# A change to a kernel

A Trainium2 kernel in raw Bass. Each change is traced through the code before it is run; then its result is given, and at the end why.

## The inputs

From the reference program:

~~~python
D_MODEL = 1024
BATCH = 1
SEQ = 256
DEPTH = 1
HEAD_DIM = 64
DIL_GROUPS = ((128, 1), (512, 4), (2048, 16))
DIL_HEADS_PER_GROUP = 4
DIL_HEADS = DIL_HEADS_PER_GROUP * len(DIL_GROUPS)
DIL_OUT = DIL_HEADS_PER_GROUP * HEAD_DIM
SB_HEADS = 8
SB_OUT = SB_HEADS * HEAD_DIM
ROPE_THETA = 500000.0
ROPE_DIMS = HEAD_DIM // 4
Q_BLOCK = 128
N_EXPERTS = 32
TOP_K = 4
D_EXPERT = D_MODEL
SWIGLU_ALPHA = 1.702
SWIGLU_LIMIT = 7.0
MOE_BLOCK = 256
NORM_EPS = 1e-6
NEG_INF = -1e30
IN_COLS = 3 * DIL_HEADS * HEAD_DIM + 3 * SB_HEADS * HEAD_DIM + 2 * D_MODEL
kernel_name = "hybrid_dilated_stickbreaking_moe_layer"
_drawn_inputs = setup_inputs
def setup_inputs(seed: int = 0) -> dict:
    key = jax.random.key(seed)
    ks = jax.random.split(key, 24)
    def normal(k, shape, scale):
        return jax.random.normal(k, shape, jnp.float32) * scale
    L, D, E, F = DEPTH, D_MODEL, N_EXPERTS, D_EXPERT
    positions = (jnp.arange(SEQ, dtype=jnp.int32)[None, :]
                 + jax.random.randint(ks[2], (BATCH, 1), 0, 4096, dtype=jnp.int32))
    return {
        "x": normal(ks[0], (BATCH, SEQ, D), 1.0),
        "c": normal(ks[1], (BATCH, D), 1.0),
        "positions": positions,
        "ada_w": normal(ks[3], (L, D, 6 * D), D ** -0.5),
        "ada_b": normal(ks[4], (L, 6 * D), 0.01),
        "norm_mix_pre": 1.0 + normal(ks[5], (L, D), 0.05),
        "norm_mix_post": 1.0 + normal(ks[6], (L, D), 0.05),
        "norm_ffn_pre": 1.0 + normal(ks[7], (L, D), 0.05),
        "norm_ffn_post": 1.0 + normal(ks[8], (L, D), 0.05),
        "w_in": normal(ks[9], (L, D, IN_COLS), D ** -0.5),
        "w_branch_a": normal(ks[10], (L, DIL_OUT, D), DIL_OUT ** -0.5),
        "w_branch_b": normal(ks[11], (L, SB_OUT, D), SB_OUT ** -0.5),
        "w_out": normal(ks[12], (L, D, D), D ** -0.5),
        "w_router": normal(ks[13], (L, D, E), D ** -0.5),
        "b_router": normal(ks[14], (L, E), 0.01),
        "w_up": normal(ks[15], (L, E, D, 2 * F), D ** -0.5),
        "b_up": normal(ks[16], (L, E, 2 * F), 0.01),
        "w_down": normal(ks[17], (L, E, F, D), F ** -0.5),
        "b_down": normal(ks[18], (L, E, D), 0.01),
    }
def setup_inputs(seed=0):
    import zlib
    import numpy as np
    out = dict(_drawn_inputs(seed))
    spreads = {}
    factors = {'b_up': 8.0, 'b_down': 8.0}
    for name, (base, spread) in spreads.items():
        noise = np.random.default_rng([zlib.crc32(name.encode()), seed]).standard_normal(out[name].shape)
        drawn = base * np.exp(spread * noise) if base else spread * noise
        out[name] = __import__('jax').numpy.asarray(drawn.astype(out[name].dtype))
    for name, factor in factors.items():
        out[name] = (out[name] * factor).astype(out[name].dtype)
    return out
~~~

## The kernel

This version passes the check below. Parts that the changes do not touch are left out, as marked.

~~~python
from contextlib import ExitStack
import numpy as np
import concourse.bass as bass
from concourse import mybir
ALU = mybir.AluOpType
ACT = mybir.ActivationFunctionType
F32 = mybir.dt.float32
I32 = mybir.dt.int32
AX_X = mybir.AxisListType.X
ds = bass.ds
P = 128
D = 1024
KT = D // P
T = 256
TT = T // P
HD = 64
NG, SLOTS = 3, 4
DIL_W = NG * SLOTS * HD
SB_H = 8
SB_W = SB_H * HD
QA, KA, VA = 0, DIL_W, 2 * DIL_W
QB = 3 * DIL_W
KB, VB = QB + SB_W, QB + 2 * SB_W
GA = QB + 3 * SB_W
GB = GA + D
HALF = 8
E = 32
TOPK = 4
F = 1024
FT = F // P
LIMIT, ALPHA = 7.0, 1.702
EPS = 1e-6
SCALE = HD ** -0.5
NEG = -1e30
CW = 512
RING = 6
PASSES = [[(4, 0)], [(2, 0)], [(2, 0), (4, 64)], [(1, 0)],
          [(1, 0), (4, 128)], [(1, 0), (2, 128)], [(1, 0), (1, 128)]]
CLASS_FROM = [33, 65, 97, 129, 161, 193]
NC = len(PASSES)
HALVES = [1, 1, 1, 1, 2, 2, 2]
TURN_BANKS = [[6], [4], [4, 5], [4, 6], [4, 5, 6], [4, 5, 6], [4, 5, 6, 7]]
GATHER_BANKS = [(5, 7), (6, 7), (7, 6), (5, 7), (4, 5), (4, 5), (4, 5)]
EXTRA_BANKS = (4, 5, 6, 4)
DOWN_BANKS = [[[4]], [[5]], [[4], [5]], [[4, 6]], [[4, 5], [6]], [[4, 5], [6]], [[4, 5], [6, 7]]]
MAX_U, MAX_T, MAX_D = 8, 4, 4
TRI = 384
def up_units(k):
    out = []
    for h in range(HALVES[k]):
        bank = 4
        for p, (G, _) in enumerate(PASSES[k]):
            each = 2 * F // HALVES[k] // G
            w = min(CW, each)
            for j in range(each // w):
                cols_ = [h * F + g * each + j * CW for g in range(G)]
                out.append((h, p, bank, w, cols_, h * each // 2 + j * CW // 2))
                bank += 1
    return out
def down_tiles(k, p):
    G = PASSES[k][p][0]
    parts = HALVES[k]
    each = KT // parts // G
    place = {}
    for h in range(parts):
        for g in range(G):
            for r in range(each):
                place[h * (KT // parts) + g * each + r] = (h * each + r, g)
    return [place[i] for i in range(FT)]
C_ID = 0
C_EPS = C_ID + P
C_SEL = C_EPS + 1
C_FREQ = C_SEL + 1
C_FIRST = C_FREQ + HALF
C_ONE, C_LE, C_GE, C_ST, C_NG, C_IOTA = (C_FIRST + i * P for i in range(6))
C_MASK = C_IOTA + T
C_I32 = C_MASK + NG * P + NG * T
C_I64 = C_I32 + P
C_STACK = C_I64 + P
C_W = C_STACK + E
R_ADAB, R_G = 0, 48
R_C = R_G + 4 * KT
R_N = R_C + KT
# ... lines 84 to 93 left out
    at = C_MASK
    for tt in range(TT):
# ... lines 96 to 108 left out
def two_pi_parts():
    a = np.float32(6.28125)
    b = np.float32(np.round((2 * np.pi - float(a)) * 2.0 ** 20) / 2.0 ** 20)
    return float(a), float(b), float(np.float32(2 * np.pi - float(a) - float(b)))
class Units:
    def __init__(self, full, free):
        self.full, self.free, self.count, self.place = full, free, [0] * 8, {}
    def add(self, name, bank):
        self.place[name] = (bank, self.count[bank])
        self.count[bank] += 1
    def bank(self, name):
        return self.place[name][0]
    def wait_free(self, eng, name):
        b, n = self.place[name]
        if not isinstance(n, int) or n > 0:
            eng.wait_ge(self.free[b], n)
    def wait_full(self, eng, name):
        b, n = self.place[name]
        eng.wait_ge(self.full[b], n + 1)
    def wait_read(self, eng, name):
        b, n = self.place[name]
        eng.wait_ge(self.free[b], n + 1)
def layer_kernel(nc, a, out):
    ctx = ExitStack()
    with ctx:
        def sb(name, width, dt=F32, rows=P):
            return ctx.enter_context(nc.sbuf_tensor(name, [rows, width], dt))
        def sem(name):
            return ctx.enter_context(nc.semaphore(name))
# ... lines 138 to 140 left out
        hT = sb("hT", KT * T)
# ... lines 142 to 144 left out
        grow = sb("grow", D)
        b_down_sb = sb("b_down_sb", D, rows=E)
# ... lines 147 to 151 left out
        small = sb("small", 96)
# ... lines 153 to 164 left out
        def slot(g):
            s = g % RING
            return ring[:, s * KT * CW:(s + 1) * KT * CW]
        def chunk(g, width=CW, kt=KT):
            return slot(g)[:, 0:kt * width].rearrange("p (k n) -> p k n", k=kt)
# ... lines 170 to 172 left out
        def region(at, shape):
            n = int(np.prod(shape))
            v = arena[:, at:at + n]
            if len(shape) == 2:
                v = v.rearrange("p (x y) -> p x y", x=shape[0])
            elif len(shape) == 3:
                v = v.rearrange("p (x y z) -> p x y z", x=shape[0], y=shape[1])
            return v
# ... lines 181 to 189 left out
        brw = region(2048, (4, T))
        h2 = region(8192, (TT, D))
        XT = region(2048, (KT, T))
        hid = region(4096, (2, F))
        hidT = region(6144, (2, F))
        Y = hid
        S = region(10240, (TT, T))
        Sg = region(10752, (2, TT * P))
        GT = region(11264, (2, T))
        GTg = {4: hT[:, 0:4 * T].rearrange("p (g t) -> p g t", g=4),
               2: hT[:, 4 * T:6 * T].rearrange("p (g t) -> p g t", g=2)}
        xw = region(11776, (8, T))
        pick = yaT[:, :].rearrange("p (c m) -> p c m", c=4)
        lg = region(13824, (8, TT * E))
        posm = region(14336, (TT, E + 1))
        gate = region(14336 + 2 * (E + 1), (TT, E + 1))
        top = region(14336 + 4 * (E + 1), (TT, 8))
        posm2 = region(14336 + 4 * (E + 1) + 16, (TT, E + 1))
        posm64 = region(0, (TT, E + 1))
        gT = region(14592, (T,))
        lpT = region(10240, (T,))
        row2 = region(4096, (D,))
        def junk(tt):
            return arena[:, 8192 + tt * D:8192 + (tt + 1) * D]
        diag1 = hT[:, 0:D]
        diag2 = region(2048, (D,))
        psum = ctx.enter_context(nc.psum_tensor("psum", [P, 8 * 512], F32))
        ps = [psum[:, b * 512:(b + 1) * 512] for b in range(8)]
        bank_full = [sem(f"bank_full{b}") for b in range(8)]
        bank_free = [sem(f"bank_free{b}") for b in range(8)]
        slot_full = [sem(f"slot_full{s}") for s in range(RING)]
        ld_cst, ld_rows, ld_x, ld_pos, ld_small = map(sem, (
            "ld_cst", "ld_rows", "ld_x", "ld_pos", "ld_small"))
        xn_ready, ec_ready, silu_ready, ang_ready, rope_ready = map(sem, (
            "xn_ready", "ec_ready", "silu_ready", "ang_ready", "rope_ready"))
        rot_done, pick_ready, sb_na, sb_e, sb_ln = map(sem, (
            "rot_done", "pick_ready", "sb_na", "sb_e", "sb_ln"))
        sb_sp, sb_l, sb_w, dl_max, dl_exp = map(sem, (
            "sb_sp", "sb_l", "sb_w", "dl_max", "dl_exp"))
        dl_p, sig_ready, merged_ready, diag_ready, x1_ready = map(sem, (
            "dl_p", "sig_ready", "merged_ready", "diag_ready", "x1_ready"))
        x1n_ready, sel_ready, lexp_ready, lmax_ready, gate_ready = map(sem, (
            "x1n_ready", "sel_ready", "lexp_ready", "lmax_ready", "gate_ready"))
        cls_ready, s_ready, g_ready, sg_ready = map(sem, (
            "cls_ready", "s_ready", "g_ready", "sg_ready"))
        m_ready, act_ready, acc_done, out_ready, stored = map(sem, (
            "m_ready", "act_ready", "acc_done", "out_ready", "stored"))
        rms_ready, sq_ready = map(sem, (
            "rms_ready", "sq_ready"))
        up_full, up_read, dn_full, dn_read, ht_full, ht_read, gt_full, gt_read, xg_full, xg_read = map(sem, (
            "up_full", "up_read", "dn_full", "dn_read", "ht_full", "ht_read", "gt_full", "gt_read",
            "xg_full", "xg_read"))
        up_tile = [sem(f"up_tile{i}") for i in range(KT)]
        dn_tile = [sem(f"dn_tile{i}") for i in range(FT // 2)]
        up_used, dn_used, gt_zero = sem("up_used"), sem("dn_used"), sem("gt_zero")
        xe_full, xe_read = sem("xe_full"), sem("xe_read")
        chain = sem("chain")
        front = []
        where = {}
        def add_chunk(name, src, kt=KT, width=CW):
            where[name] = len(front)
            front.append((src.rearrange("(k p) n -> p k n", p=P), kt, width))
        ada = a["ada_w"][0]
        w_in = a["w_in"][0]
        for m in range(4):
            add_chunk(f"ada{m}", ada[:, m * CW:(m + 1) * CW])
        for name, c0 in (("sbq", QB), ("sbk", KB), ("sbv", VB), ("qk0", 0), ("qk1", CW), ("qk2", 2 * CW), ("va0", VA)):
            add_chunk(name, w_in[:, c0:c0 + CW])
        add_chunk("va1", w_in[:, VA + CW:VA + DIL_W], KT, DIL_W - CW)
        for m in range(4):
# ... lines 260 to 268 left out
        NF = len(front)
        un = Units(bank_full, bank_free)
# ... lines 271 to 302 left out
        for dh in range(2):
# ... lines 304 to 328 left out
        def up_weights(kk):
            return slot(NF + kk // 2)[:, kk % 2 * 2 * F:(kk % 2 + 1) * 2 * F]
        def down_weights(kk):
            return slot(NF + 4 + kk // 4)[:, kk % 4 * D:(kk % 4 + 1) * D]
        def by_class(eng, cls, body, tag, root):
            only = [eng.engine]
            nc.br_cmp(cls, 0, f"{tag}_near", f"{tag}_rare1", "IS_EQ", engines=only)
            for k in range(1, NC):
                nc.switch_bb(f"{tag}_rare{k}", parent=root)
                if k < NC - 1:
                    nc.br_cmp(cls, k, f"{tag}_far{k}", f"{tag}_rare{k + 1}", "IS_EQ", engines=only)
                else:
                    nc.br(f"{tag}_far{k}", engines=only)
            with nc.body(f"{tag}_near", parent=root, valid_engines=only):
                body(0)
                nc.br(f"{tag}_done", engines=only)
            nc.switch_bb(f"{tag}_done", parent=root)
            def others():
                for k in range(1, NC):
                    with nc.body(f"{tag}_far{k}", parent=root, valid_engines=only):
                        body(k)
                        nc.br(f"{tag}_done", engines=only)
                    yield k
            return others()
# ... lines 353 to 369 left out
        def _(sp):
            rows = small_rows
            for r, name, count in ((R_C, "c", KT), (R_ADAB, "ada_b", 48), (R_G, "norm_mix_pre", KT),
                                   (R_G + KT, "norm_mix_post", KT), (R_G + 2 * KT, "norm_ffn_pre", KT),
                                   (R_G + 3 * KT, "norm_ffn_post", KT)):
                sp.dma_start(rows[r:r + count, :], a[name][0].rearrange("(k p) -> k p", p=P)).then_inc(ld_rows, 16)
            sp.dma_start(cst[:, 0:C_FIRST], a["cst"][:, 0:C_FIRST]).then_inc(ld_cst, 16)
            sp.dma_start(x3, a["x"][0].rearrange("(t p) d -> p t d", p=P)).then_inc(ld_x, 16)
            for g, (src, kt, width) in enumerate(front):
                if g >= RING:
                    sp.wait_ge(*released[names[g - RING]])
                sp.dma_start(chunk(g, width, kt), src).then_inc(slot_full[g % RING], 16)
            def up_load(e, kk):
                src = a["w_up"][0][ds(e, 1), kk * P:(kk + 1) * P, :]
                sp.dma_start(up_weights(kk), src.rearrange("e p n -> p (e n)")).then_inc(up_tile[kk], 16)
            def down_load(e, j):
                to = slot(NF + 4 + j // 2)[:, j % 2 * 2 * D:(j % 2 + 1) * 2 * D].rearrange("p (k n) -> p k n", k=2)
                src = a["w_down"][0][ds(e, 1), j * 2 * P:(j + 1) * 2 * P, :]
                sp.dma_start(to, src.rearrange("e (k p) n -> p (e k) n", p=P)).then_inc(dn_tile[j], 16)
            for kk in range(KT):
                if kk % 2 == 0:
                    sp.wait_ge(*released[names[NF + kk // 2 - RING]])
                up_load(0, kk)
            for j in range(FT // 2):
                if j % 2 == 0:
                    sp.wait_ge(*released[names[NF + 4 + j // 2 - RING]])
                down_load(0, j)
            with sp.Fori(1, E) as e:
                for kk in range(KT):
                    if kk < KT - 2:
                        sp.wait_ge(up_used, (KT - 2) * e - (KT - 2) + kk + 1)
                    elif kk == KT - 2:
                        sp.wait_ge(up_full, MAX_U * e)
                    up_load(e, kk)
                for j in range(FT // 2):
                    if j < FT // 2 - 1:
                        sp.wait_ge(dn_used, (FT // 2 - 1) * e - (FT // 2 - 1) + j + 1)
                    else:
                        sp.wait_ge(dn_full, MAX_D * e)
                    down_load(e, j)
            for tt in range(TT):
                sp.wait_ge(out_ready, 2 * (tt + 1))
                sp.dma_start(out[0, tt * P:(tt + 1) * P, :], xn3[:, tt, :]).then_inc(stored, 16)
            sp.wait_ge(stored, 16 * TT)
        @block.tensor
        def _(pe):
            def arrived(name):
                g = where[name]
                pe.wait_ge(slot_full[g % RING], 16 * (g // RING + 1))
                return g
            def fill(name, steps):
                un.wait_free(pe, name)
                for s in steps:
                    ins = pe.matmul(s[0], s[1], s[2], start=s[3], stop=s[4], skip_group_check=True)
                ins.then_inc(bank_full[un.bank(name)], 1)
            def turn(name, pairs):
                un.wait_free(pe, name)
                for o, i_, idn in pairs:
                    ins = pe.transpose(o, i_, idn)
                ins.then_inc(bank_full[un.bank(name)], 1)
            def bank(name):
                return ps[un.bank(name)]
            def tok_unit(name, w, tt, width=CW, col=0, last=True, first=True):
                o = bank(name)[:, col:col + width]
                return [(o, hT3[:, k, tt * P:(tt + 1) * P], w[:, k, 0:width], k == 0, k == KT - 1) for k in range(KT)]
            def chan_unit(name, w, m0):
                r = []
                for m in range(2):
                    c0 = (m0 + m) * P
                    r += [(bank(name)[:, m * T:(m + 1) * T], w[:, k, c0:c0 + P], hT3[:, k, :], k == 0, k == KT - 1)
                          for k in range(KT)]
                return r
            def ada_part(unit, ms, rows_sb):
                def rows(m):
                    name = f"ar{m}"
                    w = chunk(arrived(f"ada{m}"))
                    fill(name, [(bank(name)[32 * (k % 4):32 * (k % 4) + 32, :], silu_rep[:, k * 32:(k + 1) * 32],
                                 w[:, k, :], k < 4, k >= 4) for k in range(KT)])
                def columns(n, m):
                    un.wait_read(pe, f"ar{m}")
                    if n == 0:
                        un.wait_free(pe, unit)
                    for q in range(4):
                        ins = pe.matmul(bank(unit)[:, 4 * n + q:4 * n + q + 1],
                                        rows_sb[:, m % 2 * CW + q * P:m % 2 * CW + (q + 1) * P],
                                        cst[:, C_SEL:C_SEL + 1], start=True, stop=True, skip_group_check=True)
                    return ins
                pe.wait_ge(silu_ready, 1)
                for n, m in enumerate(ms):
                    rows(m)
                    if n:
                        columns(n - 1, ms[n - 1])
                columns(len(ms) - 1, ms[-1]).then_inc(bank_full[un.bank(unit)], 1)
            pe.wait_ge(ld_cst, 16)
            pe.wait_ge(ld_rows, 96)
# ... lines 465 to 472 left out
            for n in ("sbq", "sbk"):
                g = arrived(n)
                for m in range(2):
                    steps = chan_unit(f"{n}{m}", chunk(g), 2 * m)
                    if n == "sbq" and m == 0:
                        un.wait_free(pe, "sbq0")
                        for k in range(KT - 1):
                            if k % 2 == 0:
                                un.wait_read(pe, f"hT{k // 2}")
                            pe.matmul(steps[k][0], steps[k][1], steps[k][2], start=k == 0, stop=False,
                                      skip_group_check=True)
# ... lines 484 to 489 left out
            def sb_head(h):
                r = slice(h % 2 * HD, h % 2 * HD + HD)
                return sbT[r, h // 2, :], sbT[r, 4 + h // 2, :]
            def sb_scores(h):
                if h == 0:
                    for n in ("sbv0", "sbv1"):
                        un.wait_read(pe, n)
                q, k = sb_head(h)
                z = bank(f"z{h}")
                fill(f"z{h}", [(z[:, 0:T], k[:, 0:P], q, True, True),
                               (z[:, T:TRI], k[:, P:T], q[:, P:T], True, True)])
            def sb_sums(h):
                pe.wait_ge(sb_sp, h + 1)
                sp_ = sbw[:, 6 + h % 2, :]
                c = bank(f"c{h}")
                fill(f"c{h}", [(c[:, 0:T], tri_ge, sp_[:, 0:T], True, False),
                               (c[:, P:T], ones, sp_[:, T:TRI], False, True),
                               (c[:, T:TRI], tri_ge, sp_[:, T:TRI], True, True)])
            def sb_out(h):
                pe.wait_ge(sb_w, h + 1)
                w = sbw[:, 4 + h % 2, :]
                v = [vtok[:, tt, DIL_W + h * HD:DIL_W + (h + 1) * HD] for tt in range(TT)]
                name = f"sbo{h // 2}"
                if h % 2 == 0:
                    un.wait_free(pe, name)
                o = bank(name)[h % 2 * HD:h % 2 * HD + HD, :]
                pe.matmul(o[:, 0:T], v[0], w[:, 0:T], start=True, stop=False, skip_group_check=True)
                ins = pe.matmul(o[:, P:T], v[1], w[:, T:TRI], start=False, stop=True, skip_group_check=True)
                if h % 2:
                    ins.then_inc(bank_full[un.bank(name)], 1)
# ... lines 520 to 541 left out
            def gate_unit(n):
                cname = f"gate{n // 2}"
                g = arrived(cname)
                fill(f"g{n}", chan_unit(f"g{n}", chunk(g), 2 * (n % 2)))
            def dil_head(i, g):
                h = g * SLOTS + i
                r = slice(h % 2 * HD, h % 2 * HD + HD)
                return qkT[r, h // 2, :], qkT[r, 6 + h // 2, :]
# ... lines 550 to 586 left out
            for m in range(KT):
                b = bank(f"br{m}")
                fill(f"br{m}", [(b[:, 0:T], wa[:, k, m * P:(m + 1) * P],
                                        yaT[:, k * T:(k + 1) * T], k == 0, k == 1) for k in range(2)] +
                            [(b[:, T:2 * T], wb[:, k, m * P:(m + 1) * P],
                              ybT[:, k * T:(k + 1) * T], k == 0, k == 3) for k in range(4)])
            def y_unit(tt, dh):
                w = chunk(arrived(f"wo{dh}"))
                n = f"y{tt}{dh}"
                fill(n, [(bank(n)[:, :], merged[:, k, tt * P:(tt + 1) * P], w[:, k, :], k == 0, k == KT - 1)
                         for k in range(KT)])
# ... lines 598 to 600 left out
            ada_part("ada_b", range(4, 10), grow)
            def spread(unit, n, dg, half):
                pe.wait_ge(diag_ready, n)
                fill(unit, [(bank(unit)[:, :], ones, dg[:, half * 512:(half + 1) * 512], True, True)])
# ... lines 605 to 622 left out
            def turn_back(tt):
                for hf in range(2):
                    n = f"hb{tt}{hf}"
                    turn(n, [(bank(n)[:, k * P:(k + 1) * P], hT3[:, 4 * hf + k, tt * P:(tt + 1) * P], ident)
                             for k in range(4)])
            turn_back(0)
            un.wait_read(pe, "lpart")
            fill("logit", [s for tt in range(TT) for s in
                           [(ps[3][:, tt * E:(tt + 1) * E], lpT[:, tt * P:(tt + 1) * P], cst[:, C_STACK:C_STACK + E],
                             True, False),
                            (ps[3][:, tt * E:(tt + 1) * E], cst[0:1, C_ONE:C_ONE + P], b_router_sb[0:1, :],
                             False, True)]])
            turn_back(1)
            pe.wait_ge(sel_ready, 1)
            sel = lg[:, 2, :]
            fill("rank", [(ps[1][:, 0:E], tri_le, sel[:, 0:E], True, True),
                          (ps[1][:, E:2 * E], ones, sel[:, 0:E], True, False),
                          (ps[1][:, E:2 * E], tri_le, sel[:, E:2 * E], False, True),
                          (ps[1][:, 2 * E:3 * E], ones, sel[:, 0:E], True, False),
                          (ps[1][:, 2 * E:3 * E], ones, sel[:, E:2 * E], False, True)])
            spread("grow2a", 2, diag2, 0)
            spread("grow2b", 2, diag2, 1)
            pe.wait_ge(gate_ready, 1)
            turn("gateT", [(ps[2][0:E, tt * P:(tt + 1) * P], gate[:, tt, 0:E], ident) for tt in range(TT)])
            un.wait_read(pe, "gateT")
            for b in range(4):
                tt, dh = b // 2, b % 2
                un.wait_free(pe, f"acc{b}")
                pe.matmul(ps[b][:, :], gT[0:E, tt * P:(tt + 1) * P], b_down_sb[:, dh * 512:(dh + 1) * 512],
                          start=True, stop=True, skip_group_check=True)
            for n in ("hb00", "hb01", "hb10", "hb11"):
                un.wait_read(pe, n)
            un.wait_read(pe, "grow2a")
            un.wait_read(pe, "grow2b")
            pe.wait_ge(cls_ready, 1)
            def gather(b, q, first, end):
                for i in range(2):
                    for tt in range(TT):
                        ins = pe.matmul(ps[b][:, i * T:i * T + end - first], h2[:, tt, (2 * q + i) * P:(2 * q + i + 1) * P],
                                        S[:, tt, first:end], start=(tt == 0), stop=(tt == 1), skip_group_check=True)
                return ins
            def gathers(banks, i):
                for kk in range(4 * i, 4 * i + 4):
                    for tt in range(TT):
                        ins = pe.matmul(ps[banks[i]][:, kk % 4 * P:(kk % 4 + 1) * P],
                                        h2[:, tt, kk * P:(kk + 1) * P], S[:, tt, 0:P],
                                        start=(tt == 0), stop=(tt == 1), skip_group_check=True)
                ins.then_inc(xg_full, 1)
            pe.wait_ge(s_ready, 1)
            gathers(GATHER_BANKS[-1], 0)
            gathers(GATHER_BANKS[-1], 1)
            def body(e, k):
                passes, units = PASSES[k], up_units(k)
                n_u, n_t, n_d = len(units), len(TURN_BANKS[k]), sum(map(len, DOWN_BANKS[k]))
                two = HALVES[k] == 2
# ... lines 678 to 697 left out
                def up_bias(u):
                    _, p, b, w, firsts, _ = units[u]
                    G, _ = passes[p]
                    if b == 7:
                        pe.wait_ge(gt_read, e + 1)
                    for g, c0 in enumerate(firsts):
                        pe.matmul(ps[b][g * P // G:(g + 1) * P // G, 0:w], pick[:, c0 // CW, 0:P // G],
                                  bup[:, c0 % CW:c0 % CW + w], start=True, stop=False, skip_group_check=True)
                def up_step(u, kk):
                    _, p, b, w, firsts, _ = units[u]
                    G, t0 = passes[p]
                    wt = up_weights(kk)
                    for g, c0 in enumerate(firsts):
                        ins = pe.matmul(ps[b][g * P // G:(g + 1) * P // G, 0:w], XT[:, kk, t0:t0 + P // G],
                                        wt[:, c0:c0 + w], start=False, stop=kk == KT - 1, skip_group_check=True)
                    return ins
                for h in range(HALVES[k]):
                    mine = [u for u in range(n_u) if units[u][0] == h]
                    release = h == HALVES[k] - 1
                    for u in mine:
                        if h:
                            pe.wait_ge(up_read, acts + u - len(mine) + 1)
                        up_bias(u)
                    last = KT if len(mine) == 1 else KT - 2
                    for kk in range(last):
# ... lines 723 to 728 left out
                        elif release and kk < KT - 2:
                            ins.then_inc(up_used, 1)
                    if last < KT:
                        if h == 0:
# ... lines 733 to 738 left out
                def turn_four(i):
                    at = 0
                    for p, (G, _) in enumerate(passes):
                        blocks = KT // G
                        for c in range(-(-blocks // 4)):
                            if at == i:
                                b = ps[TURN_BANKS[k][i]]
                                lo, hi = 4 * c, min(4 * c + 4, blocks)
                                u = max(u for u in range(n_u) if units[u][1] == p and units[u][5] < hi * P)
                                pe.wait_ge(act_ready, acts + (n_u if two else u + 1))
                                for q in range(lo, hi):
                                    ins = pe.transpose(b[:, (q - lo) * P:(q - lo + 1) * P],
# ... lines 751 to 753 left out
                if not two:
                    pe.wait_ge(s_ready, e + 2)
                    pe.wait_ge(gt_read, e + 1)
                if k == 0 or k == 1:
                    gathers(GATHER_BANKS[k], 0)
# ... lines 759 to 765 left out
                elif k == 3:
# ... lines 767 to 769 left out
                    gathers(GATHER_BANKS[k], 1)
                else:
                    for i in range(n_t):
                        turn_four(i)
                pe.wait_ge(ht_read, MAX_T * e + MAX_T)
                for kk in range(FT):
                    if kk % 2 == 0:
                        pe.wait_ge(dn_tile[kk // 2], 16 * e + 16)
                    for p, (G, _) in enumerate(passes):
                        M, W = P // G, D // G
                        q, of = down_tiles(k, p)[kk]
                        for d, b in enumerate(DOWN_BANKS[k][p]):
                            w = min(W, CW)
                            for g in range(G):
                                ins = pe.matmul(ps[b][g * M:(g + 1) * M, 0:w],
                                                hidT[:, p, q * P + of * M:q * P + (of + 1) * M],
                                                down_weights(kk)[:, g * W + d * CW:g * W + d * CW + w],
                                                start=kk == 0, stop=kk == FT - 1, skip_group_check=True)
                            if kk == FT - 1:
                                ins.then_inc(dn_full, 1)
                    if kk % 2 and kk < FT - 1:
                        ins.then_inc(dn_used, 1)
                pe.wait_ge(dn_read, MAX_D * e + MAX_D)
                for p, (G, _) in enumerate(passes):
                    W = D // G
                    for g in range(G):
                        for tt in range(TT):
                            gates_ = (GT[:, p, :] if G == 1 else GTg[G][:, g, :])[:, tt * P:(tt + 1) * P]
                            for c0 in range(g * W, (g + 1) * W, min(W, CW)):
                                w = min(W, CW)
                                ins = pe.matmul(ps[2 * tt + c0 // CW][:, c0 % CW:c0 % CW + w], gates_,
                                                Y[:, p, c0 - g * W:c0 - g * W + w],
                                                start=False, stop=True, skip_group_check=True)
                ins.then_inc(acc_done, 1)
                if two:
                    pe.wait_ge(s_ready, e + 2)
                    gathers(GATHER_BANKS[k], 0)
                    gathers(GATHER_BANKS[k], 1)
            experts(pe, "pe", lambda e, root: [by_class(pe, pe.value_load(cls_i[0:1, ds(e, 1)]), lambda k: body(e, k), "pe", root)])
        @block.scalar
        def _(act):
            for tt in range(TT):
# ... lines 812 to 814 left out
            n_sq = [0]
            def root_mean_square(src, tt, dst, junk):
                n_sq[0] += 1
                act.activation(junk, src, ACT.Square, accum_out=small[:, dst + tt:dst + tt + 1]).then_inc(sq_ready, 1)
                act.wait_ge(sq_ready, n_sq[0])
                act.activation(small[:, dst + tt:dst + tt + 1], small[:, dst + tt:dst + tt + 1], ACT.Sqrt,
                               scale=1.0 / D, bias=cst[:, C_EPS:C_EPS + 1]).then_inc(rms_ready, 1)
            act.wait_ge(ld_cst, 16)
            for tt in range(TT):
                root_mean_square(x3[:, tt, :], tt, 18, qk[:, tt, 0:D])
            un.wait_read(act, "rows")
            act.activation(small[:, 8:16], cols[:, R_C:R_C + KT], ACT.Exp, scale=-1.0).then_inc(ec_ready, 1)
            act.wait_ge(ang_ready, 1)
            act.activation(rope[:, 4 * 16:6 * 16], rope[:, 2 * 16:4 * 16], ACT.Sin).then_inc(rope_ready, 1)
            def copy_out(name, dst, src=None):
                un.wait_full(act, name)
                b = ps[un.bank(name)]
                ins = act.activation(dst, b[:, :] if src is None else src, ACT.Copy)
                ins.then_inc(bank_free[un.bank(name)], 1)
            def two(ap):
                return ap.rearrange("p a b -> p (a b)")
            def ada_rows(ms, to):
                for m in ms:
                    copy_out(f"ar{m}", to[:, m % 2 * CW:(m % 2 + 1) * CW])
# ... lines 839 to 843 left out
            act.dma_start(b_router_sb[:, :], a["b_router"]).then_inc(ld_small, 16)
            act.dma_start(b_down_sb[:, :], a["b_down"][0]).then_inc(ld_small, 16)
            for m in range(2):
                copy_out(f"sbq{m}", two(sbT[:, 2 * m:2 * m + 2, :]))
# ... lines 848 to 851 left out
            def sb_exp(h):
                act.wait_ge(sb_na, h + 1)
                act.activation(sbw[:, 2 + h % 2, :], sbw[:, h % 2, :], ACT.Exp).then_inc(sb_e, 1)
                act.wait_ge(sb_e, h + 1)
                act.activation(sbw[:, h % 2, :], sbw[:, 2 + h % 2, :], ACT.Ln, bias=1.0).then_inc(sb_ln, 1)
            def sb_weights(h):
                act.wait_ge(sb_l, h + 1)
                act.activation(sbw[:, 4 + h % 2, :], sbw[:, 8 + h % 2, :], ACT.Exp).then_inc(sb_w, 1)
            def sb_copy(p):
                copy_out(f"sbo{p}", ybT[:, p * T:(p + 1) * T], ps[un.bank(f"sbo{p}")][:, 0:T])
# ... lines 862 to 878 left out
            def gate_copy(n):
                copy_out(f"g{n}", two(gates[:, 2 * n:2 * n + 2, :]))
# ... lines 881 to 900 left out
            for tt in range(TT):
                for dh in range(2):
                    un.wait_full(act, f"y{tt}{dh}")
                root_mean_square(psum[:, 2 * tt * 512:(2 * tt + 2) * 512], tt, 38, junk(tt))
                if tt == 1:
# ... lines 906 to 917 left out
            act.wait_ge(x1_ready, 4)
            copy_out("grow2a", grow[:, 0:512])
            copy_out("grow2b", grow[:, 512:D])
            copy_out("gateT", gT[0:E, :], ps[un.bank("gateT")][0:E, 0:T])
            def extra_out(q, n):
                return act.activation(XT[:, 2 * q:2 * q + 2, P:n],
                                      ps[EXTRA_BANKS[q]][:, :].rearrange("p (i t) -> p i t", i=2)[:, :, 0:n - P],
                                      ACT.Copy)
            def tokens_out(banks, i):
                act.activation(XT[:, 4 * i:4 * i + 4, 0:P], ps[banks[i]][:, :].rearrange("p (k t) -> p k t", k=4),
                               ACT.Copy).then_inc(xg_read, 1)
            act.wait_ge(cls_ready, 1)
            for i in range(2):
                act.wait_ge(xg_full, i + 1)
                tokens_out(GATHER_BANKS[-1], i)
            act.wait_ge(gt_zero, 1)
            def body(e, k):
                passes, units = PASSES[k], up_units(k)
                n_u = len(units)
                two = HALVES[k] == 2
                n = passes[-1][1] + P // passes[-1][0]
                act.wait_ge(gt_full, e + 1)
                act.sem_inc(sg_ready, MAX_U - n_u) if n_u < MAX_U else None
                if not two:
                    act.sem_inc(xe_read, 4)
                for p, (G, _) in enumerate(passes):
                    for g in range(G):
                        r = slice(g * P // G, (g + 1) * P // G)
                        ins = act.activation(GT[:, p, :] if G == 1 else GTg[G][r, g, :],
                                             ps[7][r, p * T:(p + 1) * T], ACT.Copy)
                ins.then_inc(gt_read, 1)
                if two:
                    for q in range(4):
                        act.wait_ge(xe_full, 4 * e + q + 1)
                        extra_out(q, n).then_inc(xe_read, 1)
                for u, (_, _, _, w, _, _) in enumerate(units):
                    act.wait_ge(g_ready, MAX_U * e + MAX_U - n_u + u + 1)
                    act.activation(xw[:, 4 + u % 2, 0:w // 2], xw[:, u % 2, 0:w // 2], ACT.Sigmoid,
                                   scale=ALPHA).then_inc(sg_ready, 1)
                for i in range(2):
                    act.wait_ge(xg_full, 2 * e + i + 3)
                    tokens_out(GATHER_BANKS[k], i)
            experts(act, "act",
                    lambda e, root: [by_class(act, act.value_load(cls_i[0:1, ds(e, 1)]), lambda k: body(e, k), "act", root)])
            act.wait_ge(acc_done, E)
            for tt in range(TT):
                root_mean_square(psum[:, 2 * tt * 512:(2 * tt + 2) * 512], tt, 46, junk(tt))
        @block.vector
        def _(v):
            n_chain = [0]
            def link(ins):
                n_chain[0] += 1
                ins.then_inc(chain, 1)
                v.wait_ge(chain, n_chain[0])
            def rstd(dst, n):
                v.wait_ge(rms_ready, 2 * n)
                link(v.reciprocal(dst, dst))
# ... lines 975 to 1012 left out
            def mod_part(unit, m0, m1):
                un.wait_full(v, unit)
                ins = v.tensor_tensor(mod[:, m0:m1], ps[un.bank(unit)][:, 0:m1 - m0], cols[:, m0:m1], ALU.add)
                ins.then_inc(bank_free[un.bank(unit)], 1)
                un.wait_read(v, unit)
            def scale_cols(dst, m0, gain):
                link(v.scalar_tensor_tensor(out=small[:, dst:dst + KT], in0=mod[:, m0:m0 + KT], scalar=1.0,
                                            in1=cols[:, R_G + gain * KT:R_G + (gain + 1) * KT],
                                            op0=ALU.add, op1=ALU.mult))
            mod_part("ada_a", 0, 16)
            scale_cols(64, 8, 0)
            for q in range(4):
                un.wait_full(v, f"hT{q}")
                for i in range(2):
                    k = 2 * q + i
# ... lines 1028 to 1030 left out
            def blocks(ap):
                return ap[:, 0:P], ap[:, T:TRI]
            def sb_first(h):
                un.wait_full(v, f"z{h}")
                z = ps[un.bank(f"z{h}")][:, 0:TRI]
                if h >= 2:
                    v.wait_ge(sb_w, h - 1)
                zs = sbw[:, 8 + h % 2, :]
                v.tensor_scalar(zs, z, SCALE, None, ALU.mult).then_inc(bank_free[un.bank(f"z{h}")], 1)
                un.wait_read(v, f"z{h}")
                v.scalar_tensor_tensor(out=sbw[:, h % 2, :], in0=zs, scalar=-1.0, in1=zs, op0=ALU.mult,
                                       op1=ALU.min).then_inc(sb_na, 1)
                link(v.tensor_scalar(sbw[:, 6 + h % 2, :], zs, 0.0, None, ALU.max))
            def sb_second(h):
                v.wait_ge(sb_ln, h + 1)
                s = sbw[:, 6 + h % 2, :]
                link(v.tensor_tensor(s, s, sbw[:, h % 2, :], ALU.add))
                for d_ in blocks(s):
                    ins = v.tensor_tensor(d_, d_, cst[:, C_ST:C_ST + P], ALU.mult)
                link(ins)
                v.sem_inc(sb_sp, 1)
            def sb_third(h):
                un.wait_full(v, f"c{h}")
                L = sbw[:, 8 + h % 2, :]
                ins = v.tensor_tensor(L, L, ps[un.bank(f"c{h}")][:, 0:TRI], ALU.subtract)
                ins.then_inc(bank_free[un.bank(f"c{h}")], 1)
                un.wait_read(v, f"c{h}")
                for d_ in blocks(L):
                    ins = v.tensor_tensor(d_, d_, cst[:, C_NG:C_NG + P], ALU.add)
                link(ins)
                v.sem_inc(sb_l, 1)
# ... lines 1062 to 1129 left out
            def diagonals(dst, m0, gain, wait=None):
                link(v.tensor_tensor(small[:, 80:88], mod[:, m0:m0 + KT],
                                     cols[:, R_G + gain * KT:R_G + (gain + 1) * KT], ALU.mult))
                for k in range(KT):
                    ins = v.tensor_scalar(dst[:, k * P:(k + 1) * P], ident, small[:, 80 + k:81 + k], None, ALU.mult)
                link(ins)
                v.sem_inc(diag_ready, 1)
# ... lines 1137 to 1142 left out
            for tt in range(TT):
                v.wait_ge(rms_ready, 3 + 2 * tt)
                link(v.reciprocal(small[:, 38 + tt:39 + tt], small[:, 38 + tt:39 + tt]))
                for dh in range(2):
                    n_ = f"y{tt}{dh}"
                    w = xn3[:, tt, dh * 512:(dh + 1) * 512]
                    ins = v.scalar_tensor_tensor(out=w, in0=ps[un.bank(n_)][:, :], scalar=small[:, 38 + tt:39 + tt],
                                                 in1=grow[:, dh * 512:(dh + 1) * 512], op0=ALU.mult, op1=ALU.mult)
                    ins.then_inc(bank_free[un.bank(n_)], 1)
                    un.wait_read(v, n_)
                    r = x3[:, tt, dh * 512:(dh + 1) * 512]
                    link(v.tensor_tensor(r, r, w, ALU.add))
# ... lines 1155 to 1213 left out
            def one_hot(e, k):
                for tt in range(TT):
                    v.tensor_scalar(S[:, tt, :], iota, posm[:, tt, ds(e, 1)], None, ALU.is_equal)
                for p, (G, t0) in enumerate(PASSES[k]):
                    slots = cst[:, {1: C_IOTA, 2: C_I64, 4: C_I32}[G]:][:, 0:P]
                    for tt in range(TT):
                        ins = v.tensor_scalar(Sg[:, p, tt * P:(tt + 1) * P], slots,
                                              {0: posm, 64: posm64, P: posm2}[t0][:, tt, ds(e, 1)],
                                              gate[:, tt, ds(e, 1)], ALU.is_equal, ALU.mult)
                ins.then_inc(s_ready, 1)
            v.wait_ge(cls_ready, 1)
            first = v.value_load(cls_i[0:1, 0:1])
            for k in range(NC):
                with v.If(first == k):
                    one_hot(0, k)
            un.wait_full(v, "hb11")
            v.memset(hT[:, 0:6 * T], 0.0).then_inc(gt_zero, 1)
            v.wait_ge(ld_small, 64)
            def body(e, k):
                passes, units = PASSES[k], up_units(k)
                n_u, n_t, n_d = len(units), len(TURN_BANKS[k]), sum(map(len, DOWN_BANKS[k]))
                base = MAX_U * e + MAX_U - n_u
                for count, missing in ((up_read, MAX_U - n_u), (g_ready, MAX_U - n_u), (m_ready, MAX_U - n_u),
                                       (act_ready, MAX_U - n_u), (ht_read, MAX_T - n_t), (dn_read, MAX_D - n_d)):
                    if missing:
                        v.sem_inc(count, missing)
                def clamped(u):
                    _, _, b, w, _, _ = units[u]
                    if u >= 2:
                        v.wait_ge(act_ready, base + u - 1)
                    v.wait_ge(up_full, base + u + 1)
                    two_ = ps[b][:, 0:w].rearrange("p (n two) -> p two n", two=2)
                    v.tensor_scalar(xw[:, u % 2, 0:w // 2], two_[:, 0, :], LIMIT, None, ALU.min).then_inc(g_ready, 1)
                    v.tensor_scalar(xw[:, 2 + u % 2, 0:w // 2], two_[:, 1, :], LIMIT, -LIMIT, ALU.min,
                                    ALU.max).then_inc(up_read, 1)
                def finish(u):
                    _, p, _, w, _, to = units[u]
                    h = w // 2
                    v.wait_ge(sg_ready, base + u + 1)
                    v.tensor_tensor(xw[:, 6 + u % 2, 0:h], xw[:, u % 2, 0:h], xw[:, 4 + u % 2, 0:h],
                                    ALU.mult).then_inc(m_ready, 1)
                    v.wait_ge(m_ready, base + u + 1)
                    v.scalar_tensor_tensor(out=hid[:, p, to:to + h], in0=xw[:, 2 + u % 2, 0:h], scalar=1.0,
                                           in1=xw[:, 6 + u % 2, 0:h], op0=ALU.add, op1=ALU.mult).then_inc(act_ready, 1)
                for u in range(n_u + 1):
                    if u < n_u:
                        clamped(u)
                    if u >= 1:
                        finish(u - 1)
                at = 0
                for p, (G, _) in enumerate(passes):
                    for lo in range(0, KT // G, 4):
                        hi = min(lo + 4, KT // G)
                        v.wait_ge(ht_full, MAX_T * e + MAX_T - n_t + at + 1)
                        v.tensor_copy(hidT[:, p, lo * P:hi * P],
                                      ps[TURN_BANKS[k][at]][:, 0:(hi - lo) * P]).then_inc(ht_read, 1)
                        at += 1
                at = 0
                for p, (G, _) in enumerate(passes):
                    w = min(D // G, CW)
                    for d, b in enumerate(DOWN_BANKS[k][p]):
                        v.wait_ge(dn_full, MAX_D * e + MAX_D - n_d + at + 1)
                        v.tensor_copy(Y[:, p, d * w:(d + 1) * w], ps[b][:, 0:w]).then_inc(dn_read, 1)
                        at += 1
            def expert(e, root):
                cls = v.value_load(cls_i[0:1, ds(e, 1)])
                v.wait_ge(xg_full, 2 * e + 1)
                v.tensor_copy(pick, ident[:, ds(e * 4, 4)].rearrange("p (c m) -> p c m", m=1).broadcast_to(
                    [P, 4, P])).then_inc(pick_ready, 1)
                v.wait_ge(xg_full, 2 * e + 2)
                v.wait_ge(gt_full, e + 1)
                v.wait_ge(xe_full, 4 * e + 4)
                following = v.value_load(cls_i[0:1, ds(e + 1, 1)])
                return [by_class(v, following, lambda k: one_hot(e + 1, k), "hot", root),
                        by_class(v, cls, lambda k: body(e, k), "dve", root)]
            experts(v, "dve", expert)
            rstd(small[:, 46:48], 4)
            un.wait_read(v, "grow2a")
            un.wait_read(v, "grow2b")
            for tt in range(TT):
                for dh in range(2):
                    w = xn3[:, tt, dh * 512:(dh + 1) * 512]
                    link(v.scalar_tensor_tensor(out=w, in0=ps[2 * tt + dh][:, :], scalar=small[:, 46 + tt:47 + tt],
                                                in1=grow[:, dh * 512:(dh + 1) * 512], op0=ALU.mult, op1=ALU.mult))
                    v.tensor_tensor(w, w, x3[:, tt, dh * 512:(dh + 1) * 512], ALU.add).then_inc(out_ready, 1)
_OUT = (1, T, D)
def kernel(**inputs):
    import concourse.bacc as _bacc
    from concourse.bass_utils import run_bass_kernel_spmd as _run
    nc = _bacc.Bacc("TRN2", target_bir_lowering=False, num_devices=1)
    arrays, a = {}, {}
    for name, value in list(inputs.items()) + [("cst", constants())]:
        v = np.ascontiguousarray(value)
        arrays[f"in_{name}"] = v
        a[name] = nc.dram_tensor(f"in_{name}", v.shape, mybir.dt.from_np(v.dtype), kind="ExternalInput").ap()
    out = nc.dram_tensor("out_0", _OUT, F32, kind="ExternalOutput").ap()
    layer_kernel(nc, a, out)
    r = _run(nc, [arrays], core_ids=[0])
    return r.results[0]["out_0"]
~~~

## The check

Each version is built for the chip and then run in the instruction-level simulator with its race detector on. The run must end, and the outputs must be finite and agree with the reference within bounds. A version can fail by a data race, a semaphore race, a deadlock, NaN or inf, wrong values, a read of memory that it has not written, or a refusal by the build. The simulator fills memory that was never written with NaN and refuses most reads of bytes that still belong to an earlier tile.

## Change 1, to the kernel above

~~~diff
--- before.py
+++ after.py
@@ -33,6 +33,7 @@
 SCALE = HD ** -0.5
 NEG = -1e30
 CW = 512
+DQ = D // 4
 RING = 6
 PASSES = [[(4, 0)], [(2, 0)], [(2, 0), (4, 64)], [(1, 0)],
           [(1, 0), (4, 128)], [(1, 0), (2, 128)], [(1, 0), (1, 128)]]
@@ -196,8 +197,6 @@
         S = region(10240, (TT, T))
         Sg = region(10752, (2, TT * P))
         GT = region(11264, (2, T))
-        GTg = {4: hT[:, 0:4 * T].rearrange("p (g t) -> p g t", g=4),
-               2: hT[:, 4 * T:6 * T].rearrange("p (g t) -> p g t", g=2)}
         xw = region(11776, (8, T))
         pick = yaT[:, :].rearrange("p (c m) -> p c m", c=4)
         lg = region(13824, (8, TT * E))
@@ -215,6 +214,7 @@
         diag2 = region(2048, (D,))
         psum = ctx.enter_context(nc.psum_tensor("psum", [P, 8 * 512], F32))
         ps = [psum[:, b * 512:(b + 1) * 512] for b in range(8)]
+        acc4 = psum[:, 0:4 * 512].rearrange("p (c t n) -> p c t n", c=4, t=TT)
         bank_full = [sem(f"bank_full{b}") for b in range(8)]
         bank_free = [sem(f"bank_free{b}") for b in range(8)]
         slot_full = [sem(f"slot_full{s}") for s in range(RING)]
@@ -241,7 +241,7 @@
             "xg_full", "xg_read"))
         up_tile = [sem(f"up_tile{i}") for i in range(KT)]
         dn_tile = [sem(f"dn_tile{i}") for i in range(FT // 2)]
-        up_used, dn_used, gt_zero = sem("up_used"), sem("dn_used"), sem("gt_zero")
+        up_used, dn_used = sem("up_used"), sem("dn_used")
         xe_full, xe_read = sem("xe_full"), sem("xe_read")
         chain = sem("chain")
         front = []
@@ -646,10 +646,10 @@
             turn("gateT", [(ps[2][0:E, tt * P:(tt + 1) * P], gate[:, tt, 0:E], ident) for tt in range(TT)])
             un.wait_read(pe, "gateT")
             for b in range(4):
-                tt, dh = b // 2, b % 2
                 un.wait_free(pe, f"acc{b}")
-                pe.matmul(ps[b][:, :], gT[0:E, tt * P:(tt + 1) * P], b_down_sb[:, dh * 512:(dh + 1) * 512],
-                          start=True, stop=True, skip_group_check=True)
+                for tt in range(TT):
+                    pe.matmul(acc4[:, b, tt, :], gT[0:E, tt * P:(tt + 1) * P], b_down_sb[:, b * DQ:(b + 1) * DQ],
+                              start=tt == 0, stop=True, skip_group_check=True)
             for n in ("hb00", "hb01", "hb10", "hb11"):
                 un.wait_read(pe, n)
             un.wait_read(pe, "grow2a")
@@ -791,15 +791,13 @@
                         ins.then_inc(dn_used, 1)
                 pe.wait_ge(dn_read, MAX_D * e + MAX_D)
                 for p, (G, _) in enumerate(passes):
-                    W = D // G
-                    for g in range(G):
+                    for q in range(4 // G):
                         for tt in range(TT):
-                            gates_ = (GT[:, p, :] if G == 1 else GTg[G][:, g, :])[:, tt * P:(tt + 1) * P]
-                            for c0 in range(g * W, (g + 1) * W, min(W, CW)):
-                                w = min(W, CW)
-                                ins = pe.matmul(ps[2 * tt + c0 // CW][:, c0 % CW:c0 % CW + w], gates_,
-                                                Y[:, p, c0 - g * W:c0 - g * W + w],
-                                                start=False, stop=True, skip_group_check=True)
+                            for g in range(G):
+                                r = slice(g * P // G, (g + 1) * P // G)
+                                ins = pe.matmul(acc4[:, g * 4 // G + q, tt, :], GT[r, p, tt * P:(tt + 1) * P],
+                                                Y[r, p, q * DQ:(q + 1) * DQ], start=False, stop=True,
+                                                skip_group_check=True)
                 ins.then_inc(acc_done, 1)
                 if two:
                     pe.wait_ge(s_ready, e + 2)
@@ -930,7 +928,6 @@
             for i in range(2):
                 act.wait_ge(xg_full, i + 1)
                 tokens_out(GATHER_BANKS[-1], i)
-            act.wait_ge(gt_zero, 1)
             def body(e, k):
                 passes, units = PASSES[k], up_units(k)
                 n_u = len(units)
@@ -940,12 +937,8 @@
                 act.sem_inc(sg_ready, MAX_U - n_u) if n_u < MAX_U else None
                 if not two:
                     act.sem_inc(xe_read, 4)
-                for p, (G, _) in enumerate(passes):
-                    for g in range(G):
-                        r = slice(g * P // G, (g + 1) * P // G)
-                        ins = act.activation(GT[:, p, :] if G == 1 else GTg[G][r, g, :],
-                                             ps[7][r, p * T:(p + 1) * T], ACT.Copy)
-                ins.then_inc(gt_read, 1)
+                act.activation(GT[:, 0:len(passes), :],
+                               ps[7][:, 0:len(passes) * T].rearrange("p (c t) -> p c t", t=T), ACT.Copy).then_inc(gt_read, 1)
                 if two:
                     for q in range(4):
                         act.wait_ge(xe_full, 4 * e + q + 1)
@@ -961,7 +954,7 @@
                     lambda e, root: [by_class(act, act.value_load(cls_i[0:1, ds(e, 1)]), lambda k: body(e, k), "act", root)])
             act.wait_ge(acc_done, E)
             for tt in range(TT):
-                root_mean_square(psum[:, 2 * tt * 512:(2 * tt + 2) * 512], tt, 46, junk(tt))
+                root_mean_square(acc4[:, :, tt, :], tt, 46, junk(tt).rearrange("p (c n) -> p c n", c=4))
         @block.vector
         def _(v):
             n_chain = [0]
@@ -1226,8 +1219,6 @@
             for k in range(NC):
                 with v.If(first == k):
                     one_hot(0, k)
-            un.wait_full(v, "hb11")
-            v.memset(hT[:, 0:6 * T], 0.0).then_inc(gt_zero, 1)
             v.wait_ge(ld_small, 64)
             def body(e, k):
                 passes, units = PASSES[k], up_units(k)
@@ -1293,8 +1284,10 @@
             for tt in range(TT):
                 for dh in range(2):
                     w = xn3[:, tt, dh * 512:(dh + 1) * 512]
-                    link(v.scalar_tensor_tensor(out=w, in0=ps[2 * tt + dh][:, :], scalar=small[:, 46 + tt:47 + tt],
-                                                in1=grow[:, dh * 512:(dh + 1) * 512], op0=ALU.mult, op1=ALU.mult))
+                    link(v.scalar_tensor_tensor(out=w.rearrange("p (c n) -> p c n", c=2),
+                                                in0=acc4[:, 2 * dh:2 * dh + 2, tt, :], scalar=small[:, 46 + tt:47 + tt],
+                                                in1=grow[:, dh * 512:(dh + 1) * 512].rearrange("p (c n) -> p c n", c=2),
+                                                op0=ALU.mult, op1=ALU.mult))
                     v.tensor_tensor(w, w, x3[:, tt, dh * 512:(dh + 1) * 512], ALU.add).then_inc(out_ready, 1)
 _OUT = (1, T, D)
 def kernel(**inputs):
~~~

### Trace

1. The diff in order:
 - `DQ = D // 4` = 256 is added, and the two `GTg` views over `hT` are removed.
 - `acc4` views `psum[:, 0:2048]` as (c=4, t=2, n=256).
 - Semaphore `gt_zero` is dropped.
 - The `b_down` seed in banks 0..3 now does two 256-column matmuls per bank, with `start=tt == 0`.
 - The scatter into banks 0..3 now uses row slices `GT[r, p, ...]` and `Y[r, p, ...]`.
 - ScalarE drops its `gt_zero` wait, copies bank 7 to `GT` in one activation, and takes the last RMS over `acc4[:, :, tt, :]`.
 - VectorE drops the `hb11` wait and the `hT` memset, and its final multiply reads `acc4[:, 2*dh:2*dh+2, tt, :]`.

2. Layout of `acc4`. Element (c, t, n) is column c*512 + t*256 + n. Bank c therefore holds output columns 256c..256c+255, with token tile 0 in words 0..255 and tile 1 in words 256..511. Each matmul output is 256 fp32 within one bank. The largest index is 3*512+256+255 = 2047, which is in bounds.

3. Seed. Does the second matmul of a bank lose or corrupt the first? For b=0, tt=0 has `start=True`: the written-bits of all of bank 0 are cleared, then set on words 0..255. For tt=1, `start=False` meets clear bits on words 256..511 and overwrites. The Trainium skill's PSUM page states this behaviour, with the clear covering the whole 2 KiB bank. Had both used `start=True`, tile 0's bits would be lost and the first scatter would overwrite it; `start=tt == 0` avoids that. M is 128, so all four quadrants are covered. `b_down_sb[:, b*DQ:(b+1)*DQ]` ends at 1024 for b=3. `un.wait_free(pe, f"acc{b}")` still comes before each bank's first write, and `un.wait_read(pe, "gateT")` still precedes the reads of `gT`.

4. Scatter arithmetic, G=4 (class 0). `range(4 // G)` gives q=0. For tt=0 and g=0..3 the bank is `g * 4 // G + q` = g, rows are 32g..32g+31 and Y columns are 0..255. The down matmul put output columns g*256.. on partitions g*32 (`down_weights(kk)[:, g * W + ...]`, output `ps[b][g * M:(g + 1) * M, 0:w]`), so bank g receives its own columns.
 G=2: q=0,1 and banks 2g+q. With g=1, q=1, Y columns 256..511 go to bank 3, output columns 768..1023, which is 512+256.
 G=1: q=0..3, bank q, rows 0..127, Y columns 256q.. up to 1024.
 All three match the old mapping.

5. Gate rows. Does `GT[r, p]` hold the right tokens for group g? `Sg` uses `C_I32`, `C_I64` or `C_IOTA` for G=4, 2, 1. The constants are left out in part, but the old code copied `ps[7][r, p*T:(p+1)*T]` to partitions r of `GTg[G][r, g, :]` and contracted with zeros elsewhere. Contracting over r alone gives the same sum. Those zeros came from the memset, so removing it loses nothing once the slice bounds the contraction.

6. Writers of the new operands. `GT[:, 0:len(passes), :]` is 1 or 2 by 256 columns on all partitions. The source is 256 or 512 columns of bank 7, whose partitions were all read before as well, since g ran over every r. Arena words 11264..11775 end exactly where `xw` begins. Y width: class 0 copies w=256 and reads 256; G=2 copies 512 and reads 512; G=1 copies two 512s. Nothing unwritten is read.

7. Row slices. Stationary and moving operands both start at partition 32g or 64g, so they match; output starts at partition 0. The tensor page of the Trainium skill lists row starts 0/32/64/96, so g=3 at 96 is legal. `sb_head` already slices 64 rows at 0 or 64.

8. Can two row tiles write one bank at once? The skill warns that different row tiles writing one bank collide.
 - G=4: the issue is banks 0,1,2,3 for tt=0, then 0,1,2,3 for tt=1. Bank g is always written from rows 32g, the same tile.
 - G=2: banks 0,2,0,2,1,3,1,3. Banks 0 and 1 come from rows 0..63, banks 2 and 3 from rows 64..127.
 - Class 2 changes from G=2 to G=4: bank 1 moves from rows 0..63 to 32..63, bank 3 from 64..127 to 96..127, bank 0 from 0..63 to 0..31, and bank 2 from 64..127 to 64..95. Each new tile lies inside the rows of the one before but has 32 rows against 64, so it is of another tiling mode, and the collision that the PSUM page reports is between row tiles of one tiling mode.
 - Classes 4 and 5 go from full rows to tiles inside them; class 6 is full throughout.
 - Neighbours on the queue are down matmuls before and gathers or the next expert's work after, in banks 4..7 in the printed lines.
 Within the scatter, the fixed bank per row tile closes this.

9. Order of GT against its readers. For HALVES 1, `pe.wait_ge(gt_read, e + 1)` is printed. For classes 4 and 5 the up units are in banks 4,5,6, so the `b == 7` wait in `up_bias` never fires. Is GT then unordered? ScalarE issues the GT copy before its sigmoids. Its queue is strict FIFO, the sigmoids increment `sg_ready`, `finish` waits on it and increments `act_ready`, and later `dn_read` >= 4e+4 follows. The single new copy is in the old place, and pass 0 already depended on this path.

10. WAR on GT at the next expert. ScalarE waits `gt_full` >= e+2, raised by PE work. Its exact line is left out, but GT for G=1 already relied on it. If the increment is in the next body, matmuls complete in program order and the scatter of e is finished.

11. Removed `gt_zero` and `hb11` waits. Did anything else lean on them? The memset was the only printed VectorE write to `hT` there, and `GTg` was the only later use. ScalarE's body still starts with `gt_full`. PE itself waits for all four `hb` reads before any gather, and VectorE's `expert` waits `xg_full`. No remaining wait names `gt_zero`.

12. `acc_done` is on the last scatter matmul (g=G-1, tt=1). Matmuls end in program order, including concurrent tiles, so `act.wait_ge(acc_done, E)` covers banks 0..3.

13. Final RMS. Input and `junk` are both [128, 4, 256]; the latter is 1024 words at 8192+tt*1024. The accumulator adds over the free elements, giving one [P,1] sum of 1024 squares. A read over several banks is allowed on trn2. VectorE waits `rms_ready` >= 8 in `rstd(..., 4)`, after both ScalarE reads, so they never share a bank at once.

14. Final multiply. Banks 2dh and 2dh+1, half tt, give columns dh*512..dh*512+511, in the order of `w` and `grow`. All three operands are [128, 2, 256], with one tensor from PSUM. The add and its `out_ready` increment are unchanged.

15. Weighing. No fault was found. The riskiest new access is the row-tiled write into banks 0..3; step 8's fixed pairing of row group and bank, set by `acc4[:, g * 4 // G + q, tt, :]`, closes it. Remaining doubt is builder treatment of the 96-row start and the three-dimensional accumulated activation. The forecast is a pass.

Verdict before the run: it passes the check (chance of passing: 84 in 100).

### Result

The version passed the check. It also gave the right result on a Trainium2 chip.

## Why change 1 passed

A near version failed with a data race:

~~~text
PsumBankConflict: PSUM bank conflict (core 0): PE WRITE(psum) and the earlier PE WRITE(psum) both use PSUM bank 2, partitions 0-31, and nothing orders them: the earlier instruction is PE instruction #921 and engine PE is only synchronized with PE instructions through #914. PSUM collision: two Tensor Engine matmuls from different row tiles (stationary operands at SBUF partitions 32 and 0, tiling mode 32x128) write the same PSUM bank quadrant (partitions 0-127 and 0-127) without ordering. The PE array runs different row tiles of one tiling mode concurrently; on trn2 this is NRT error 1004 (PSUM_COLLISION) at 4 or more fp32 columns per matmul and silently wrong sums at 1-2 columns.
[cut]
~~~

From that version to this one (the hunks that bear on the fault; 2 others are left out):

~~~diff
--- before.py
+++ after.py
@@ -34,4 +34,5 @@
 NEG = -1e30
 CW = 512
+DQ = D // 4
 RING = 6
 PASSES = [[(4, 0)], [(2, 0)], [(2, 0), (4, 64)], [(1, 0)],
@@ -214,4 +215,5 @@
         psum = ctx.enter_context(nc.psum_tensor("psum", [P, 8 * 512], F32))
         ps = [psum[:, b * 512:(b + 1) * 512] for b in range(8)]
+        acc4 = psum[:, 0:4 * 512].rearrange("p (c t n) -> p c t n", c=4, t=TT)
         bank_full = [sem(f"bank_full{b}") for b in range(8)]
         bank_free = [sem(f"bank_free{b}") for b in range(8)]
@@ -645,8 +647,8 @@
             un.wait_read(pe, "gateT")
             for b in range(4):
-                tt, dh = b // 2, b % 2
                 un.wait_free(pe, f"acc{b}")
-                pe.matmul(ps[b][:, :], gT[0:E, tt * P:(tt + 1) * P], b_down_sb[:, dh * 512:(dh + 1) * 512],
-                          start=True, stop=True, skip_group_check=True)
+                for tt in range(TT):
+                    pe.matmul(acc4[:, b, tt, :], gT[0:E, tt * P:(tt + 1) * P], b_down_sb[:, b * DQ:(b + 1) * DQ],
+                              start=tt == 0, stop=True, skip_group_check=True)
             for n in ("hb00", "hb01", "hb10", "hb11"):
                 un.wait_read(pe, n)
@@ -790,14 +792,11 @@
                 pe.wait_ge(dn_read, MAX_D * e + MAX_D)
                 for p, (G, _) in enumerate(passes):
-                    W, w = D // G, min(D // G, CW)
-                    for half in range(TT):
-                        for n_ in range(max(G, 2)):
-                            g = n_ // 2 + G // 2 * (n_ % 2) if G > 1 else 0
-                            tt = (n_ // 2 + half) % TT if G == 4 else half
-                            c0 = g * W + (n_ * CW if G == 1 else 0)
-                            r = slice(g * P // G, (g + 1) * P // G)
-                            ins = pe.matmul(ps[2 * tt + c0 // CW][:, c0 % CW:c0 % CW + w],
-                                            GT[r, p, tt * P:(tt + 1) * P], Y[r, p, c0 - g * W:c0 - g * W + w],
-                                            start=False, stop=True, skip_group_check=True)
+                    for q in range(4 // G):
+                        for tt in range(TT):
+                            for g in range(G):
+                                r = slice(g * P // G, (g + 1) * P // G)
+                                ins = pe.matmul(acc4[:, g * 4 // G + q, tt, :], GT[r, p, tt * P:(tt + 1) * P],
+                                                Y[r, p, q * DQ:(q + 1) * DQ], start=False, stop=True,
+                                                skip_group_check=True)
                 ins.then_inc(acc_done, 1)
                 if two:
~~~

The likeliest break is the scatter, where matmuls on different row tiles (`GT[r, p, ...]`, r at 32g for G=4) accumulate into PSUM. Both the PSUM page and the message give the deciding rule: different row tiles of one tiling mode must not write one bank × quadrant unordered, and queue order is not enough.

The near version kept token tile tt in banks 2*tt and 2*tt+1. For G=4 its half 0 wrote g0 to bank 0, g2 to bank 1, g1 to bank 2 and g3 to bank 3. Half 1 then put g0 with tt=1 in bank 2, two matmuls after g1. That is likely the reported pair: bank 2, stationary operands at partitions 32 and 0, mode 32x128. Rotating tt only spaced the writes out.

In this version `acc4[:, g * 4 // G + q, tt, :]` makes the bank depend on g and q, with tt choosing a half of the bank. For G=4, bank g takes only rows from 32g. For G=2, banks 0 and 1 take rows from 0, banks 2 and 3 rows from 64. No two row tiles of one pass meet in a bank.

The shared bank also needs `start=tt == 0` in the seed: a second `start=True` would clear token tile 0's written-bits, and its first scatter would overwrite the bias (not run).

The trace in hindsight. The forecast was right. Step 8 decided it, listing banks 0,1,2,3 twice for G=4 and 0,2,0,2,1,3,1,3 for G=2, each bank tied to one row group; step 3 closed the written-bits risk. Step 10 rests on the left-out line that raises `gt_full`, and step 5 partly on left-out constants. The result settles step 15's doubts: the build took the row start at 96 and the multi-bank activation with its accumulator output, and the chip run was right too.

To carry over. When a full-height matmul is split into row tiles that accumulate in PSUM, list (bank, first row) for every matmul in issue order and require that unordered row tiles of one mode never share a bank × quadrant. If the accumulator layout moves to achieve this, recheck that only the first matmul in each shared bank clears the written-bits.
